# A change to a kernel

A Trainium2 kernel in raw Bass. Each change is traced through the code before it is run; then its result is given, and at the end why.

## The inputs

From the reference program:

~~~python
D_MODEL = 1024
BATCH = 1
SEQ = 256
DEPTH = 2
PLE_DIM = 256
SC_WIDTH = 512
SC_CONV = 3
GLA_HEADS = 4
GLA_DK = 64
GLA_DV = 128
GLA_GATE_RANK = 16
GLA_TAU = 16.0
GLA_CHUNK = 64
MLA_HEADS = 4
MLA_NOPE = 128
MLA_ROPE = 64
MLA_V = 128
MLA_Q_RANK = 256
MLA_KV_RANK = 128
ROPE_THETA = 10000.0
Q_BLOCK = 128
N_GROUPS = 8
EXPERTS_PER_GROUP = 8
N_EXPERTS = N_GROUPS * EXPERTS_PER_GROUP
TOP_K = 2
EXPERT_HIDDEN = 256
MOE_BLOCK = 128
DN_ALPHA = (2 * DEPTH) ** 0.25
DN_BETA = (8 * DEPTH) ** -0.25
LN_EPS = 1e-5
RMS_EPS = 1e-6
GLA_QK = GLA_HEADS * GLA_DK
GLA_VW = GLA_HEADS * GLA_DV
MLA_QK = MLA_NOPE + MLA_ROPE
MLA_VW = MLA_HEADS * MLA_V
IN_SPLIT_SIZES = (SC_WIDTH, SC_WIDTH, SC_WIDTH,
                  GLA_QK, GLA_QK, GLA_VW, GLA_GATE_RANK, GLA_VW,
                  MLA_Q_RANK, MLA_KV_RANK, MLA_ROPE,
                  D_MODEL, D_MODEL, D_MODEL)
BR_WIDTH = SC_WIDTH + GLA_VW + MLA_VW
kernel_name = "hybrid_conv_gla_mla_hmoe_deepnorm"
~~~

The reference program's inputs, by name, type and shape:

~~~text
x: float32 [1, 256, 1024]
p: float32 [2, 1, 256, 256]
positions: int32 [1, 256]
ln0_g: float32 [1024]
ln0_b: float32 [1024]
w_in: float32 [2, 1024, 6608]
w_conv: float32 [2, 3, 512]
w_gla_gate: float32 [2, 16, 256]
b_gla_gate: float32 [2, 256]
gla_norm_g: float32 [2, 128]
mla_q_norm_g: float32 [2, 256]
mla_kv_norm_g: float32 [2, 128]
w_uq: float32 [2, 256, 768]
w_ukv: float32 [2, 128, 1024]
w_br: float32 [2, 1536, 1024]
w_o: float32 [2, 1024, 1024]
ln1_g: float32 [2, 1024]
ln1_b: float32 [2, 1024]
w_grp: float32 [2, 1024, 8]
b_grp: float32 [2, 8]
w_exp: float32 [2, 1024, 8, 8]
b_exp: float32 [2, 8, 8]
w_gate: float32 [2, 64, 1024, 256]
w_up: float32 [2, 64, 1024, 256]
w_down: float32 [2, 64, 256, 1024]
ln2_g: float32 [2, 1024]
ln2_b: float32 [2, 1024]
w_ple_gate: float32 [2, 1024, 1024]
b_ple_gate: float32 [2, 1024]
w_ple_up: float32 [2, 256, 1024]
ln3_g: float32 [2, 1024]
ln3_b: float32 [2, 1024]
~~~

## The kernel

This version passes the check below. Parts that the changes do not touch are left out, as marked.

~~~python
from contextlib import ExitStack
import numpy as np
import concourse.bass as bass
from concourse import mybir
F32 = mybir.dt.float32
I32 = mybir.dt.int32
U32 = mybir.dt.uint32
ALU = mybir.AluOpType
ACT = mybir.ActivationFunctionType
AX = mybir.AxisListType
D, SEQ, DEPTH, PLE = 1024, 256, 2, 256
T, K = SEQ // 128, D // 128
SC, GH, DK, DV, LR, CH = 512, 4, 64, 128, 16, 64
TAU = 16.0
MH, NOPE, ROPE, MV, QR, KVR = 4, 128, 64, 128, 256, 128
NG, EPG, NE, HID = 8, 8, 64, 256
# ... lines 17 to 19 left out
NLG = NG + NE
# ... lines 21 to 27 left out
C_GATE = C_LAT + LAT
RING = 12
SLOT = 2048
GROUPS = NE // 4
OVER = 16
ALLG = GROUPS + OVER // 4
ROUND = 2
# ... lines 35 to 38 left out
BROW = {"a": 0, "b": 1, "c": 2}
# ... lines 40 to 48 left out
assert len(JOBS) % 4 == 0
JOBS_OF = [len([j for j in JOBS[p::4] if j != "none"]) for p in range(4)]
UNITS = ["lat0", "lat1", "gr0", "gr1", "gqk0", "gqk1", "gv0", "gv1", "uq", "ukv", "ab0", "ab1", "ac0", "ac1",
# ... lines 52 to 54 left out
        UNITS += [f"gate_{_b}{_h}0", f"gate_{_b}{_h}1", f"wbr_{_b}{_h}"]
UNITS += ["wo_0", "wo_1", "wo_2", "wo_3", "ln1"]
MOE0 = len(UNITS)
MOE_UNITS = ALLG * 12
TAIL = ["p", "pup", "pgw0", "pgw1", "pgw2", "pgw3", "bple", "ln2", "ln3"]
# ... lines 60 to 66 stand in the diff
    order, last, landings, over_landings, layers = list(range(RING)), {}, {}, {}, []
    last[order[-1]], landings[order[-1]] = 0, 1
    for L in range(DEPTH):
        r = [order[(MOE0 + i) % RING] for i in range(RING)]
        gate = [[EARLY + j for j in range(4)], [r[6], LATE, r[7], r[8]]]
        up = [[EARLY + 4, EARLY + 5, r[0], r[1]], [r[9], r[10], SIG, MERGED]]
        down = [r[2:6], [r[11], XSLOT, r[4], r[5]]]
        slots = [order[q % RING] for q in range(MOE0)]
        for s in range(ALLG):
            slots += gate[s % 2] + up[s % 2] + down[s % 2]
        slots += [r[0], r[1], r[2], r[3], r[6], r[7], r[8], r[9], r[10]]
        prev, land, over = [], [], []
        for i in range(RING, SLOTS):
            last[i] = None
        for q, slot in enumerate(slots):
            prev.append(last.get(slot))
            last[slot] = 1 + L * PER_LAYER + q
            table = over_landings if MOE0 + 12 * MID <= q < MOE0 + 12 * (MID + OVERG) else landings
            table[slot] = table.get(slot, 0) + 1
            land.append(landings.get(slot, 0))
            over.append(over_landings.get(slot, 0))
        carried = order[-1]
        order = [r[4], r[5], r[11], r[0], r[1], r[2], r[3], r[6], r[7], r[8], r[9], r[10]]
        layers.append(dict(slots=slots, prev=prev, land=land, over=over, carried=carried))
# ... lines 91 to 98 stand in the diff
        def sb(name, shape, dt=F32):
            return ctx.enter_context(nc.sbuf_tensor(name, shape, dt))
        def sem(name):
            return ctx.enter_context(nc.semaphore(name))
        ring = sb("ring", [128, RING, SLOT])
        x = sb("x", [128, T, D])
        xT = sb("xT", [128, K, SEQ])
        ident = sb("ident", [128, 128])
        gmask = sb("gmask", [128, 128], I32)
        smask = sb("smask", [128, 128])
        tri = sb("tri", [128, 128])
        ones = sb("ones", [128, 128])
        iota = sb("iota", [128, NE])
        iota32m = sb("iota32m", [128, 7])
        cos = sb("cos", [128, T, ROPE // 2])
        sin = sb("sin", [128, T, ROPE // 2])
        pads = sb("pads", [128, 2560])
# ... lines 116 to 129 stand in the diff
        mv = sb("mv", [128, T, 2])
        rstd = sb("rstd", [128, T])
        NS = 19592
        S = sb("scratch", [128, NS])
        used = [0]
        def area(n):
            o = used[0]
            used[0] += n
            assert used[0] <= NS, used[0]
# ... lines 139 to 149 left out
        merged = v2(oM, K, SEQ)
# ... lines 151 to 183 left out
        assert used[0] == slot0 + 8 * SLOT
# ... lines 185 to 189 left out
        ybT = v2(oK, GH, SEQ)
# ... lines 191 to 196 left out
        glrT = za[0:LR, 0, :]
        gmask_f = qk[:, 0, 0:128]
        used[0] = 0
        Pw = [v2(area(256), T, 128) for _ in range(2)]
        NR = 4 * (ALLG + 1)
        rankx = v2(area(T * NR), T, NR)
        wx = v2(area(T * NR), T, NR)
        nov = v2(area(NE), NE)
        cum = v2(area(NE), NE)
        ov = v2(area(4 * OVER), 4, OVER)
# ... lines 207 to 213 stand in the diff
        PwT = pads[:, 1792:2048]
        Psel = [pads[:, 2048 + 256 * i:2304 + 256 * i].rearrange("p (t n) -> p t n", t=T) for i in range(2)]
        lg = pads[:, 1024:1168].rearrange("p (t n) -> p t n", t=T)
        rt = pads[:, 1168:1296].rearrange("p (t n) -> p t n", t=T)
        asg = pads[:, 1296:1424].rearrange("p (t n) -> p t n", t=T)
        alpha_ident = pads[:, 1424:1552]
        big = [pads[:, 1024 * i:1024 * i + 1024].rearrange("p (a b) -> p a b", a=OVER) for i in range(2)]
        oe = sb("oe", [128, OVER + 1], I32)
        idx = sb("idx", [128, 4, 8], U32)
# ... lines 223 to 226 left out
        ps = ctx.enter_context(nc.psum_tensor("ps", [128, 8, 512], F32))
        full = [sem(f"job_full{p}") for p in range(4)]
        free = [sem(f"job_free{p}") for p in range(4)]
        landed = [sem(f"landed{i}") for i in range(SLOTS)]
        over_landed = [sem(f"over_landed{i}") for i in range(SLOTS)]
        ring_free = sem("ring_free")
# ... lines 233 to 249 left out
        P_ready, gathered, xg_a, xg_d = sem("P_ready"), sem("gathered"), sem("xg_by_act"), sem("xg_by_dve")
        pwt_full, pwt_ready = sem("pwt_full"), sem("pwt_ready")
        h_full, silu_ready, h_ready = sem("h_full"), sem("silu_ready"), sem("h_ready")
        ht_full, ht_ready = sem("ht_full"), sem("ht_ready")
        y_full, y_ready = sem("y_full"), sem("y_ready")
        combined = sem("combined")
# ... lines 256 to 259 left out
        def bank(p, i=0):
# ... lines 261 to 280 left out
        def slot_ap(i):
            if i < RING:
                return ring[:, i, :]
            if i == XSLOT:
                return x.rearrange("p t d -> p (t d)")
            o = slot0 + SLOT * (i - RING)
            return S[:, o:o + SLOT]
        def unit(name, L):
            return slot_ap(PLAN[L]["slots"][unit_pos(name)])
        def wait_unit(eng, name, L):
            q = unit_pos(name)
            eng.wait_ge(landed[PLAN[L]["slots"][q]], 16 * PLAN[L]["land"][q])
        def wait_ln3(eng, L):
            if L:
                wait_unit(eng, "ln3", L - 1)
            else:
                eng.wait_ge(landed[PLAN[0]["carried"]], 16)
        def once(eng, name, L):
            eng.wait_ge(ev[name], L + 1)
        def alone(eng):
            eng.sem_inc(passed, 1)
        class Chain:
            def __init__(self, eng, s):
                self.eng, self.s, self.base, self.c = eng, s, 0, 0
            def link(self, ins):
                self.c += 1
                ins.then_inc(self.s, 1)
                self.eng.wait_ge(self.s, self.base + self.c)
        def xT_turn(L, rnd, t):
            return 6 * L + 2 * rnd + t + 1
        def power(L, what, t=0):
# ... lines 312 to 315 left out
        def _(sp):
            def issue(q, L, src, dst):
                wait_slot(q, L)
                sp.dma_start(dst, src).then_inc(landed[PLAN[L]["slots"][q]], 16)
            def wait_slot(q, L):
                slot, prev = PLAN[L]["slots"][q], PLAN[L]["prev"][q]
                if prev is not None:
                    sp.wait_ge(ring_free, prev + 1)
# ... lines 324 to 326 left out
                elif slot == SIG:
                    sp.wait_ge(sig_used, 4 * L + 4)
                elif slot == MERGED:
                    sp.wait_ge(ring_free, 1 + L * PER_LAYER + unit_pos("wo_3") + 1)
                elif slot >= RING:
                    reader = unit_pos("wbr_b1" if slot == LATE else "gate_c11")
                    sp.wait_ge(ring_free, 1 + L * PER_LAYER + reader + 1)
# ... lines 334 to 338 left out
            def small_loads(L):
                sp.wait_ge(x_ready, 6 * L + 1)
                sp.dma_start(wlr[:, :, :], a["w_in"][L:L + 1, :, C_LR:C_LR + LR]
                               .rearrange("l (k p) n -> p (l k) n", p=128)).then_inc(small, 16)
                sp.dma_start(wgg[:, :], a["w_gla_gate"][L:L + 1, :, :].rearrange("l r n -> (l r) n")).then_inc(small, 16)
                sp.dma_start(gnorm[:, :], a["gla_norm_g"][L:L + 1, :].to_broadcast([128, DV])).then_inc(small, 16)
                sp.dma_start(vec[0:12, :], a["w_conv"][L:L + 1, :, :].rearrange("l k (t p) -> (l k t) p", p=128)).then_inc(small, 16)
                sp.dma_start(vec[12:14, :], a["b_gla_gate"][L:L + 1, :].rearrange("l (t p) -> (l t) p", p=128)).then_inc(small, 16)
                sp.dma_start(vec[14:16, :], a["mla_q_norm_g"][L:L + 1, :].rearrange("l (t p) -> (l t) p", p=128)).then_inc(small, 16)
                sp.dma_start(vec[16:17, :], a["mla_kv_norm_g"][L:L + 1, :]).then_inc(small, 16)
                sp.dma_start(wr[:, :, 0:NG], a["w_grp"][L:L + 1, :, :].rearrange("l (k p) n -> p (l k) n", p=128)).then_inc(small, 16)
                sp.dma_start(wr[:, :, NG:NLG], a["w_exp"][L:L + 1, :, :].rearrange("l (k p) n -> p (l k) n", p=128)).then_inc(small, 16)
                sp.dma_start(br[:, 0:NG], a["b_grp"][L:L + 1, :].to_broadcast([128, NG])).then_inc(small, 16)
                sp.dma_start(br[:, NG:NLG], a["b_exp"][L:L + 1, :].to_broadcast([128, NE])).then_inc(small, 16)
# ... lines 353 to 356 left out
            sp.wait_ge(pre[0], 16)
            for L in range(DEPTH):
                for q, name in enumerate(UNITS):
# ... lines 360 to 369 left out
                    elif name.startswith("gate_"):
                        c0 = C_GATE + D * BROW[name[5]] + 512 * int(name[6])
                        rows_unit(q, L, a["w_in"], 512 * int(name[7]), 4, c0, 512)
# ... lines 373 to 376 left out
                    elif name == "ln1":
                        issue(q, L, a["ln1"][L:L + 1, :, :].rearrange("l g d -> l (g d)")
                              .to_broadcast([128, 2 * D]), slot_ap(PLAN[L]["slots"][q]))
                def load(q, n, experts, arrived, step=None):
                    slot, w = PLAN[L]["slots"][q + n], (a["w_gate"], a["w_up"], a["w_down"])[n // 4]
                    if step is None:
                        wait_slot(q + n, L)
                    else:
                        sp.wait_ge(ring_free, step + (PLAN[L]["prev"][q + n] + 1))
                    alone(sp)
                    src = w[bass.ds(experts[n % 4], 1), :, :]
                    src = src.rearrange("e (p k) n -> p (e k n)", k=K) if n < 8 else \
                        src.rearrange("e (p c) n -> p (e c n)", c=2)
                    sp.dma_start(slot_ap(slot), src).then_inc(arrived[slot], 16)
                def load_group(q, experts, arrived, step=None, part=range(12)):
                    for n in part:
                        load(q, n, experts, arrived, step)
                def experts_of(s, g=None):
                    if g is None:
# ... lines 396 to 411 stand in the diff
                with sp.If(n_over > 0):
                    once(sp, "table_ready", L)
                    alone(sp)
                    with sp.Fori(0, OVERG // 2) as g:
                        for uu in range(2):
                            es = [sp.value_load(oe[0:1, bass.ds(g * 8 + (4 * uu + j), 1)], min_val=0, max_val=NE - 1)
                                  for j in range(4)]
                            load_group(MOE0 + 12 * (MID + uu), [e + L * NE for e in es], over_landed, g * 24)
                with sp.Else():
# ... lines 421 to 428 stand in the diff
                        issue(q, L, a[name][L:L + 1, :, :].rearrange("l g d -> l (g d)")
                              .to_broadcast([128, 2 * D]), slot_ap(PLAN[L]["slots"][q]))
                    elif name == "p":
                        rows_unit(q, L, a["p"], 0, T, 0, PLE)
# ... lines 433 to 436 left out
                    elif name == "bple":
                        issue(q, L, a["b_ple_gate"][L:L + 1, :].to_broadcast([128, D]),
                              slot_ap(PLAN[L]["slots"][q])[:, 0:D])
            for t in range(T):
                sp.wait_ge(xfinal, xT_turn(DEPTH, 0, t))
                sp.dma_start(a["out"][0, 128 * t:128 * t + 128, :], x[:, t, :]).then_inc(out_done, 16)
            sp.wait_ge(out_done, 16 * T)
        @block.gpsimd
        def _(pool):
            for sm in (*free, x_ready):
                pool.sem_inc(sm, 1)
# ... lines 448 to 453 left out
            pool.memset(ident[:, :], 0.0).then_inc(pool_chain, 1)
            pool.wait_ge(pool_chain, 1)
            pool.affine_select(out=ident[:, :], in_=ident[:, :], compare_op=ALU.not_equal, fill=1.0, base=0,
# ... lines 457 to 477 left out
            def rsqrt(out, ms, eps, n):
                pool.tensor_scalar(out, ms, eps, None, ALU.add).then_inc(eps_added, 1)
                pool.wait_ge(eps_added, n)
                pool.tensor_tensor(out, out, minus_half[:, 0:out.shape[1]], ALU.pow).then_inc(power_out, 1)
# ... lines 482 to 486 left out
            for L in range(DEPTH):
# ... lines 488 to 491 left out
                for i in range(3):
                    for t in range(T):
                        rsqrt_of_norm(L, f"ln{i + 1}", t, 6 * L + 2 * i + t + 3)
                    if i == 1 and L + 1 < DEPTH:
                        for t in range(T):
                            wait_full(pool, f"acc{t}", L)
                        pool.memset(pads[:, :], 0.0).then_inc(pads_zero, 1)
        @block.tensor
        def _(pe):
            mm = pe.matmul
# ... lines 502 to 505 left out
            def fm(name, units, L, nk=K, rhs=None, m_of=None):
# ... lines 507 to 512 left out
                for m in range(4):
                    for k in range(nk):
                        ins = mm(out[:, m * SEQ:m * SEQ + SEQ], w[k // per][:, k % per, m * 128:m * 128 + 128],
# ... lines 516 to 520 left out
            def tm_tile(name, units, L, ncols, t):
# ... lines 522 to 526 left out
                for k in range(K):
                    ins = mm(half(name, t)[:, 0:ncols], xT[:, k, 128 * t:128 * t + 128], w[k // 4][:, k % 4, :],
                             start=(k == 0), stop=(k == K - 1))
# ... lines 530 to 538 left out
            def pe_release(n):
                pending[0] += n
            def flush(ins):
                if pending[0]:
                    ins.then_inc(ring_free, pending[0])
# ... lines 544 to 550 stand in the diff
                    start_job(name, L)
                    if n == 0:
                        pe.wait_ge(x_ready, xT_turn(L, rnd, t) + 1)
                    for kk in range(4):
                        k = 4 * n + kk
                        ins = pe.transpose(half(name, 0)[:, kk * 128:kk * 128 + 128],
                                           x[:, t, k * 128:k * 128 + 128], ident[:, :])
# ... lines 558 to 563 left out
            def tm_quarter(name, unit_names, lhsT, L, t, n, between=None):
                start_job(name, L)
                for k in range(K):
# ... lines 567 to 569 left out
                    ins = mm(half(name, 0), lhsT[:, k, 128 * t:128 * t + 128], w[:, k % 2, n * 512:n * 512 + 512],
                             start=(k == 0), stop=(k == K - 1))
                    if k == 0:
                        flush(ins)
                    if between is not None and k == K // 2 - 1:
# ... lines 575 to 578 left out
            pe.transpose(ps[:, 6, 0:16], ln0rows, ident[0:16, 0:16]).then_inc(ln0_full, 1)
            keep_clock(half("xT0_lo", 0).rearrange("p (a n) -> p a n", a=4), IDLE["first LayerNorm"])
            transposes_of_x("xT", 0, 0, 0)
            for L in range(DEPTH):
# ... lines 583 to 628 left out
                first = True
                for h in range(MH):
                    for k in range(2):
                        ins = mm(pair("qn")[:, h * SEQ:h * SEQ + SEQ], wuq[:, k, h, 0:NOPE], cqT[:, k, :],
                                 start=(k == 0), stop=(k == 1))
                        if first:
                            flush(ins)
                            first = False
# ... lines 637 to 798 left out
                def begin_acc(t):
                    start_job(f"acc{t}", L)
                    pe.wait_ge(xfinal, xT_turn(L, 1, t))
                    for n in range(2):
                        ins = mm(half(f"acc{t}", n), alpha_ident, x[:, t, 512 * n:512 * n + 512],
# ... lines 804 to 807 left out
                once(pe, "alpha_ready", L)
# ... lines 809 to 811 left out
                keep_clock(ps[:, 7, :].rearrange("p (a n) -> p a n", a=4), IDLE["second tile"])
# ... lines 813 to 815 left out
                keep_clock(half("rank", 1).rearrange("p (a n) -> p a n", a=4), IDLE["router"])
                once(pe, "asg_ready", L)
                r = half("rank", 0)
                pe_release(1)
                flush(mm(r[:, 0:NE], tri[:, :], asg[:, 0, :], start=True, stop=True))
                mm(r[:, NE:2 * NE], tri[:, :], asg[:, 1, :], start=True, stop=False)
                mm(r[:, NE:2 * NE], ones[:, :], asg[:, 0, :], start=False, stop=True)
                mm(r[:, 2 * NE:3 * NE], ones[:, :], asg[:, 0, :], start=True, stop=False)
                ins = mm(r[:, 2 * NE:3 * NE], ones[:, :], asg[:, 1, :], start=False, stop=True)
                end_job("rank", ins)
                wait_read(pe, "logit1", L)
# ... lines 827 to 888 stand in the diff
                    if ends:
# ... lines 890 to 911 stand in the diff
                    pin = unit("p", L)[:, 0:T * PLE].rearrange("p (t n) -> p t n", t=T)
                    for i in range(2):
                        for t in range(T):
# ... lines 915 to 925 stand in the diff
                    w = unit("pup", L).rearrange("p (k n) -> p k n", k=2)
                    for k in range(2):
                        ins = mm(half(f"pu{n}", t), pT[:, k, 128 * t:128 * t + 128],
                                 w[:, k, n * 512:n * 512 + 512], start=(k == 0), stop=(k == 1))
                    if t == T - 1:
# ... lines 931 to 951 left out
        def _(act):
            ch = Chain(act, act_chain)
            link = ch.link
            def done(name, ins):
# ... lines 956 to 964 left out
            act.dma_start(slot_ap(PLAN[0]["carried"]), a["ln0"].rearrange("g d -> (g d)").unsqueeze(0).to_broadcast([128, 2 * D])
                          ).then_inc(landed[PLAN[0]["carried"]], 16)
# ... lines 967 to 979 left out
            for L in range(DEPTH):
# ... lines 981 to 1032 left out
                for t in range(T):
                    for h in range(GH):
                        i = 40 + 4 * t + h
                        ins = act.activation(junk[:, 4 * t + h, :], half("glao", t)[:, h * 128:h * 128 + 128], ACT.Square,
                                             scale=DV ** -0.5, accum_out=st[:, i:i + 1])
# ... lines 1038 to 1040 left out
                once(act, "ya_ready", L)
                for b in BRANCHES:
                    for h in range(2):
# ... lines 1044 to 1049 left out
                        done(name, act.activation(sig[n % 2].rearrange("p a n -> p (a n)"), pair(name), ACT.Sigmoid))
# ... lines 1051 to 1053 left out
                act.mul(alpha_ident, ident[:, :], ALPHA).then_inc(ev["alpha_ready"], 1)
                xT_low("x1T", L, 0, vecT[:, 17:33])
                def permuted(t):
                    wait_full(act, f"logit{t}", L)
                    act.wait_ge(xfinal, xT_turn(L, 1, t))
                    return act.copy(xT[:, :, 128 * t:128 * t + 128], x[:, t, :].rearrange("p (q k) -> p k q", k=K))
                xT_low("x1T", L, 1, vecT[:, 17:33])
                permuted(0)
                permuted(1).then_inc(ev["xp_ready"], 1)
                once(act, "gmax_ready", L)
                for t in range(T):
                    ins = act.activation(rt[:, t, 40:48], lg[:, t, 0:NG], ACT.Exp, bias=rt[:, t, 16:17],
                                         accum_out=rt[:, t, 17:18])
# ... lines 1067 to 1095 stand in the diff
                copy_out("pu1", L, pus[:, 1, :, :].rearrange("p t n -> p (t n)"), pair("pu1"))
                xT_low("x2T", L, 1, vecT[:, 33:49])
                for t in range(T):
                    for n in range(2):
                        if (t, n) == (1, 1) and L + 1 < DEPTH:
# ... lines 1101 to 1104 left out
        def _(dve):
            ch = Chain(dve, dve_chain)
            link = ch.link
            def done(name, ins):
# ... lines 1109 to 1145 left out
            dve.tensor_copy(lnT[:, :], ps[:, 6, 0:16]).then_inc(lnT_ready, 1)
# ... lines 1147 to 1168 left out
            for L in range(DEPTH):
# ... lines 1170 to 1218 left out
                last = bcum.rearrange("p i (c n) -> p i c n", c=4)[:, :, :, 63]
# ... lines 1220 to 1410 left out
                for t in range(T):
                    dve.tensor_scalar(wx[:, t, 0:NE], iota[:, :], rt[:, t, 25:26], rt[:, t, 23:24], ALU.is_equal, ALU.mult)
# ... lines 1413 to 1415 left out
                link(dve.tensor_tensor(wx[:, :, 0:NE], wx[:, :, 0:NE], big[0][:, 0:2, :], ALU.add))
                wait_full(dve, "rank", L)
                rk = half("rank", 0)
                dve.scalar_tensor_tensor(rankx[:, :, 0:NE], rk[:, 0:2 * NE].rearrange("p (t e) -> p t e", t=2), 1.0,
                                         asg, ALU.add, ALU.mult)
                ins = dve.tensor_copy(cnt, rk[:, 2 * NE:3 * NE])
                done("rank", ins)
                wait_read(dve, "rank", L)
                dve.memset(rankx[:, :, NE + OVER:NR], -1.0)
                dve.memset(wx[:, :, NE + OVER:NR], 0.0)
                link(dve.tensor_scalar(rankx[:, :, 0:NE], rankx[:, :, 0:NE], 1.0, None, ALU.subtract))
                def build_P(col, pb):
                    iota_b = iota[:, 0:32].unsqueeze(1).to_broadcast([128, 4, 32])
                    for t in range(T):
                        o = Psel[pb][:, t, :].rearrange("p (j r) -> p j r", j=4)
                        ins = dve.tensor_tensor(o, rankx[:, t, col].unsqueeze(2).to_broadcast([128, 4, 32]), iota_b,
                                                ALU.is_equal)
                    link(ins)
                    for t in range(T):
                        ins = dve.tensor_tensor(Pw[pb][:, t, :].rearrange("p (j r) -> p j r", j=4),
                                                Psel[pb][:, t, :].rearrange("p (j r) -> p j r", j=4),
# ... lines 1437 to 1442 stand in the diff
                link(dve.tensor_reduce(cum[:, 0:1], nov, AX.X, ALU.add))
                signal("over_ready", dve.tensor_copy(oe[:, OVER:OVER + 1], cum[:, 0:1]))
                def table():
                    i16 = iota[:, 0:OVER].unsqueeze(2).to_broadcast([128, OVER, NE])
                    def over_e(ap):
                        return ap.unsqueeze(1).to_broadcast([128, OVER, NE])
                    link(dve.tensor_tensor_scan(cum, ones[:, 0:NE], nov, 0.0, ALU.mult, ALU.add))
# ... lines 1450 to 1453 left out
                    link(dve.tensor_tensor(ov[:, 2, :], iota[:, 0:OVER], ov[:, 1, :], ALU.subtract))
                    link(dve.tensor_scalar(ov[:, 2, :], ov[:, 2, :], 1.0, 32.0, ALU.add, ALU.mult))
                    signal("table_ready", dve.tensor_scalar(oe[:, 0:OVER], ov[:, 0, :], float(NE - 1), None, ALU.min))
                    link(dve.tensor_tensor(big[0], over_e(iota[:, :]),
                                           ov[:, 0, :].unsqueeze(2).to_broadcast([128, OVER, NE]), ALU.is_equal))
                    for t in range(T):
                        link(dve.tensor_tensor(big[1], big[0], over_e(rankx[:, t, 0:NE]), ALU.mult))
                        link(dve.tensor_reduce(rankx[:, t, NE:NE + OVER], big[1], AX.X, ALU.add))
                        dve.tensor_tensor(rankx[:, t, NE:NE + OVER], rankx[:, t, NE:NE + OVER], ov[:, 2, :],
# ... lines 1463 to 1486 stand in the diff
                    dve.wait_ge(combined, L * (ALLG - 1) + MID)
                    table()
                    alone(dve)
# ... lines 1490 to 1497 stand in the diff
                    for sm, n in ((P_ready, 1), (xg_d, 1), (pwt_ready, 1), (h_ready, 1), (dve_chain, OVER_LINKS)):
                        dve.sem_inc(sm, n * OVERG)
# ... lines 1500 to 1508 stand in the diff
                        link(dve.bn_stats(st6[:, t, h, :], half(f"acc{t}", h)))
                    moments(t)
                for t in range(T):
                    dve.wait_ge(power_out, power(L, "ln2", t))
# ... lines 1513 to 1516 left out
                    dve.sem_inc(free[job(f"acc{t}")[0]], 1)
# ... lines 1518 to 1524 left out
                def ple(t, n):
                    o, name = slice(512 * n, 512 * n + 512), f"pg{t}{n}"
                    wait_full(dve, name, L)
                    done(name, dve.tensor_tensor(pgs[:, n, t, :], half(name, 0), unit("bple", L)[:, o], ALU.add))
# ... lines 1529 to 1532 left out
                last = L + 1 == DEPTH
# ... lines 1534 to 1573 left out
~~~

## The check

Each version is built for the chip and then run in the instruction-level simulator with its race detector on. The run must end, and the outputs must be finite and agree with the reference within bounds. A version can fail by a data race, a semaphore race, a deadlock, NaN or inf, wrong values, a read of memory that it has not written, or a refusal by the build. The simulator fills memory that was never written with NaN and refuses most reads of bytes that still belong to an earlier tile.

## Change 1, to the kernel above

~~~diff
--- before.py
+++ after.py
@@ -60,7 +60,7 @@
 TAIL0 = MOE0 + MOE_UNITS
 PER_LAYER = TAIL0 + len(TAIL)
 OVERG = OVER // 4
-MID = GROUPS - ROUND
+MID = GROUPS // 2
 SIG, MERGED, EARLY, LATE, XSLOT = RING + 1, RING, RING + 2, RING + 8, RING + 9
 SLOTS = RING + 10
 def plan():
@@ -91,8 +91,10 @@
     return layers
 PLAN = plan()
 SMALL_LOADS = 14
-IDLE = {"first LayerNorm": 6, "second tile": 1, "router": 2, "first P": 1, "hidden": 4, "second LayerNorm": 6}
+IDLE = {"first LayerNorm": 6, "second tile": 1, "router": 2, "first P": 1, "last up": 8, "second LayerNorm": 6}
 ROUND_LINKS, OVER_LINKS, TABLE_LINKS = ROUND, 1, 15
+SECTIONS = ((0, 0), (MID, MID + OVERG))
+PAIRS = (MID - 2) // 2
 def build(nc, a):
     ctx = ExitStack()
     with ctx:
@@ -116,14 +118,15 @@
         qpad = pads[:, 0:1024].rearrange("p (h n) -> p h n", h=GH)
         ATm = pads[:, 1024:2048].rearrange("p (t h n) -> p t h n", t=T, h=GH)
         krp = pads[:, 2048:2560].rearrange("p (t i n) -> p t i n", t=T, i=2)
-        wlr = sb("wlr", [128, K, LR])
-        wgg = sb("wgg", [LR, GH * DK])
-        gnorm = sb("gnorm", [128, DV])
-        vec = sb("vec", [65, 128])
+        mats = sb("mats", [128, 1288])
+        wlr = mats[:, 0:128].rearrange("p (k n) -> p k n", k=K)
+        gnorm = mats[:, 128:256]
+        wr = mats[:, 256:832].rearrange("p (k n) -> p k n", k=K)
+        br = mats[:, 832:904]
+        wgg = mats[0:LR, 904:1160]
+        vec = mats[0:65, 1160:1288]
         vecT = sb("vecT", [128, 65])
         lnT = sb("lnT", [128, 16])
-        wr = sb("wr", [128, K, NLG])
-        br = sb("br", [128, NLG])
         st = sb("st", [128, 64])
         minus_half = sb("minus_half", [128, 8])
         st6 = sb("st6", [128, T, 2, 6])
@@ -207,7 +210,7 @@
         cnt = v2(area(NE), NE)
         assert used[0] <= slot0
         xgT = pads[:, 0:1024].rearrange("p (k n) -> p k n", k=K)
-        ysb = pads[:, 0:1024]
+        ysb = mats[:, 0:1024]
         silu = pads[:, 1024:1280]
         hperm = pads[:, 1280:1536].rearrange("p (c n) -> p c n", c=2)
         hT = pads[:, 1536:1792].rearrange("p (c n) -> p c n", c=2)
@@ -396,16 +399,19 @@
                         return [L * NE + 4 * s + j for j in range(4)]
                     return [g * 8 + (L * NE + 4 * s + j) for j in range(4)]
                 GATE_UP, DOWN_LO, DOWN_HI = range(8), range(8, 10), range(10, 12)
-                load_group(MOE0, experts_of(0), landed)
-                load_group(MOE0 + 12, experts_of(1), landed, None, GATE_UP)
-                load_group(MOE0 + 12, experts_of(1), landed, None, DOWN_LO)
-                with sp.Fori(0, (MID - 2) // 2) as g:
-                    for uu in range(2):
-                        two, one = 2 + uu, 1 + uu
-                        load_group(MOE0 + 12 * two, experts_of(two, g), landed, g * 24, GATE_UP)
-                        load_group(MOE0 + 12 * one, experts_of(one, g), landed, g * 24, DOWN_HI)
-                        load_group(MOE0 + 12 * two, experts_of(two, g), landed, g * 24, DOWN_LO)
-                load_group(MOE0 + 12 * (MID - 1), experts_of(MID - 1), landed, None, DOWN_HI)
+                def load_section(m, s, pairs):
+                    load_group(MOE0 + 12 * s, experts_of(m), landed)
+                    load_group(MOE0 + 12 * (s + 1), experts_of(m + 1), landed, None, GATE_UP)
+                    load_group(MOE0 + 12 * (s + 1), experts_of(m + 1), landed, None, DOWN_LO)
+                    with sp.Fori(0, pairs) as g:
+                        for uu in range(2):
+                            two, one = 2 + uu, 1 + uu
+                            load_group(MOE0 + 12 * (s + two), experts_of(m + two, g), landed, g * 24, GATE_UP)
+                            load_group(MOE0 + 12 * (s + one), experts_of(m + one, g), landed, g * 24, DOWN_HI)
+                            load_group(MOE0 + 12 * (s + two), experts_of(m + two, g), landed, g * 24, DOWN_LO)
+                    done = 2 * pairs + 1
+                    load_group(MOE0 + 12 * (s + done), experts_of(m + done), landed, None, DOWN_HI)
+                load_section(*SECTIONS[0], PAIRS)
                 once(sp, "over_ready", L)
                 alone(sp)
                 n_over = sp.value_load(oe[0:1, OVER:OVER + 1], min_val=0, max_val=OVER)
@@ -421,8 +427,9 @@
                     sp.sem_inc(ring_free, 12 * OVERG)
                     for q in range(MOE0 + 12 * MID, MOE0 + 12 * (MID + OVERG)):
                         sp.sem_inc(over_landed[PLAN[L]["slots"][q]], 16)
-                for s in range(MID, GROUPS):
-                    load_group(MOE0 + 12 * (s + OVERG), experts_of(s), landed)
+                load_section(*SECTIONS[1], PAIRS - 1)
+                for m in range(GROUPS - 2, GROUPS):
+                    load_group(MOE0 + 12 * (m + OVERG), experts_of(m), landed)
                 for i, name in enumerate(TAIL):
                     q = TAIL0 + i
                     if name in ("ln2", "ln3"):
@@ -544,7 +551,7 @@
                     pending[0] = 0
             def keep_clock(out, n):
                 for _ in range(n):
-                    mm(out, ident[:, :], ident[:, :].unsqueeze(1).to_broadcast([128, 4, 128]), start=True, stop=True)
+                    mm(out, ident[:, :], ident[:, :].unsqueeze(1).to_broadcast([128, out.shape[1], 128]), start=True, stop=True)
             def transposes_of_x(prefix, rnd, L, t):
                 for n, part in enumerate(("lo", "hi")):
                     name = f"{prefix}{t}_{part}"
@@ -827,62 +834,68 @@
                 wait_read(pe, "rank", L)
                 keep_clock(ps[:, 0, :].rearrange("p (a n) -> p a n", a=4), IDLE["first P"])
                 once(pe, "xp_ready", L)
-                def group(s, pb, p_count, q0, arrived, count, step=0, idle=0, ends=False, beside=None):
-                    def wslot(n):
-                        q = q0 + n
-                        turn = 16 * PLAN[L][count][q]
-                        slot = PLAN[L]["slots"][q]
-                        pe.wait_ge(arrived[slot], turn if isinstance(step, int) else step * (16 if n < 10 else 32) + turn)
-                        return slot_ap(slot)
-                    pe.wait_ge(P_ready, p_count)
+                def slot_of(s, n, arrived, count, step):
+                    q = MOE0 + 12 * s + n
+                    turn = 16 * PLAN[L][count][q]
+                    slot = PLAN[L]["slots"][q]
+                    pe.wait_ge(arrived[slot], turn if isinstance(step, int) else step * (16 if n < 10 else 32) + turn)
+                    return slot_ap(slot)
+                def gather(c, pb):
+                    pe.wait_ge(P_ready, c)
                     for k in range(K):
                         for t in range(T):
                             ins = mm(ps[:, k // 4, (k % 4) * 128:(k % 4) * 128 + 128], xT[:, k, 128 * t:128 * t + 128],
                                      Psel[pb][:, t, :], start=(t == 0), stop=(t == T - 1))
                     ins.then_inc(gathered, 1)
-                    for t in range(T):
-                        ins = pe.transpose(ps[:, 3, 256 + 128 * t:384 + 128 * t], Pw[pb][:, t, :], ident[:, :])
-                    ins.then_inc(pwt_full, 1)
-                    pe.wait_ge(xg_a, s + 1)
-                    pe.wait_ge(xg_d, s + 1)
+                def gather_taken(c):
+                    pe.wait_ge(xg_a, c)
+                    pe.wait_ge(xg_d, c)
+                def gate_up(s, arrived, count, step=0, first=False, idle=0):
                     for i in range(2):
-                        w = [wslot(4 * i + j).rearrange("p (k n) -> p k n", k=K) for j in range(4)]
+                        w = [slot_of(s, 4 * i + j, arrived, count, step).rearrange("p (k n) -> p k n", k=K)
+                             for j in range(4)]
                         for k in range(K):
                             for j in range(4):
                                 ins = mm(ps[32 * j:32 * j + 32, 2, i * 256:i * 256 + 256],
                                          xgT[:, k, 32 * j:32 * j + 32], w[j][:, k, :],
                                          start=(k == 0), stop=(k == K - 1))
+                                if i == 0 and k == 0 and j == 0 and not first:
+                                    ins.then_inc(ring_free, 1)
                                 if i == 1 and k == K - 1 and j == 2:
                                     ins.then_inc(ring_free, 3)
                         if i == 0:
                             ins.then_inc(ring_free, 4)
+                            keep_clock(ps[:, 3, 0:256].rearrange("p (a n) -> p a n", a=2), idle)
                     ins.then_inc(h_full, 1)
-                    pe.wait_ge(h_ready, s + 1)
-                    for c in range(2):
-                        ins = pe.transpose(ps[:, 3, 128 * c:128 * c + 128], hperm[:, c, :], ident[:, :])
-                        if c == 0:
+                def hidden_transposes(c, pb):
+                    pe.wait_ge(h_ready, c)
+                    for cc in range(2):
+                        ins = pe.transpose(ps[:, 3, 128 * cc:128 * cc + 128], hperm[:, cc, :], ident[:, :])
+                        if cc == 0:
                             ins.then_inc(ring_free, 1)
                     ins.then_inc(ht_full, 1)
-                    keep_clock(ps[:, 0, :].rearrange("p (a n) -> p a n", a=4), idle)
-                    pe.wait_ge(ht_ready, s + 1)
-                    w = [wslot(8 + j).rearrange("p (c n) -> p c n", c=2) for j in range(4)]
+                    for t in range(T):
+                        ins = pe.transpose(ps[:, 3, 256 + 128 * t:384 + 128 * t], Pw[pb][:, t, :], ident[:, :])
+                    ins.then_inc(pwt_full, 1)
+                def down(s, c, arrived, count, step=0):
+                    pe.wait_ge(ht_ready, c)
+                    w = [slot_of(s, 8 + j, arrived, count, step).rearrange("p (c n) -> p c n", c=2) for j in range(4)]
                     for n in range(2):
-                        for c in range(2):
+                        for cc in range(2):
                             for j in range(4):
-                                ins = mm(ps[32 * j:32 * j + 32, n, :], hT[:, c, 32 * j:32 * j + 32],
-                                         w[j][:, c, n * 512:n * 512 + 512], start=(c == 0), stop=(c == 1))
-                                if n == 1 and c == 1 and j == 2:
+                                ins = mm(ps[32 * j:32 * j + 32, n, :], hT[:, cc, 32 * j:32 * j + 32],
+                                         w[j][:, cc, n * 512:n * 512 + 512], start=(cc == 0), stop=(cc == 1))
+                                if n == 1 and cc == 1 and j == 2:
                                     ins.then_inc(ring_free, 3)
                     ins.then_inc(y_full, 1)
-                    pe.wait_ge(pwt_ready, s + 1)
-                    if beside is not None:
-                        beside()
-                    pe.wait_ge(y_ready, s + 1)
+                def combine(c, alone_behind=False, ends=False):
+                    pe.wait_ge(y_ready, c)
+                    pe.wait_ge(pwt_ready, c)
                     for t in range(T):
                         for n in range(2):
                             ins = mm(half(f"acc{t}", n), PwT[:, 128 * t:128 * t + 128],
                                      ysb[:, n * 512:n * 512 + 512], start=False, stop=True, skip_group_check=True)
-                            if t == 0 and n == 0:
+                            if alone_behind and t == 0 and n == 0:
                                 ins.then_inc(ring_free, 1)
                         if t == 0 and ends:
                             end_job("acc0", ins)
@@ -890,22 +903,6 @@
                         end_job("acc1", ins)
                     else:
                         ins.then_inc(combined, 1)
-                with pe.Fori(0, MID // 2) as g:
-                    for uu in range(2):
-                        group(g * 2 + (L * ALLG + uu), uu, g * 2 + (L * ALLG + uu + 1), MOE0 + 12 * uu,
-                              landed, "land", step=g)
-                once(pe, "over_ready", L)
-                alone(pe)
-                n_over = pe.value_load(oe[0:1, OVER:OVER + 1], min_val=0, max_val=OVER)
-                with pe.If(n_over > 0):
-                    with pe.Fori(0, OVERG // 2) as g:
-                        for uu in range(2):
-                            group(g * 2 + (L * ALLG + MID + uu), 1, g * 2 + (L * ALLG + MID + uu + 2),
-                                  MOE0 + 12 * (MID + uu), over_landed, "over", step=g)
-                with pe.Else():
-                    pe.drain()
-                    for sm in (gathered, pwt_full, h_full, ht_full, y_full, combined):
-                        pe.sem_inc(sm, OVERG)
                 def p_transposes():
                     start_job("pTr", L)
                     wait_unit(pe, "p", L)
@@ -915,11 +912,47 @@
                             o = i * SEQ + t * 128
                             ins = pe.transpose(pair("pTr")[:, o:o + 128], pin[:, t, i * 128:i * 128 + 128], ident[:, :])
                     end_job("pTr", ins)
-                for m in range(MID, GROUPS - 1):
-                    group(L * ALLG + m + OVERG, m % 2, L * ALLG + m + OVERG + 1, MOE0 + 12 * (m + OVERG), landed, "land")
-                m = GROUPS - 1
-                group(L * ALLG + m + OVERG, m % 2, L * ALLG + m + OVERG + 1, MOE0 + 12 * (m + OVERG), landed, "land",
-                      idle=IDLE["hidden"], ends=True, beside=p_transposes)
+                def section(s0, ends):
+                    c0 = L * ALLG + s0
+                    def turn(uu, c, step, idle=0):
+                        gather(c + 2, (uu + 1) % 2)
+                        hidden_transposes(c + 1, uu % 2)
+                        gather_taken(c + 2)
+                        down(s0 + uu, c + 1, landed, "land", step)
+                        gate_up(s0 + uu + 1, landed, "land", step, idle=idle)
+                        combine(c + 1)
+                    gather(c0 + 1, 0)
+                    gather_taken(c0 + 1)
+                    gate_up(s0, landed, "land", first=True)
+                    with pe.Fori(0, PAIRS) as g:
+                        for uu in range(2):
+                            turn(uu, g * 2 + (c0 + uu), g)
+                    turn(MID - 2, c0 + MID - 2, 0, IDLE["last up"] if ends else 0)
+                    hidden_transposes(c0 + MID, 1)
+                    down(s0 + MID - 1, c0 + MID, landed, "land")
+                    if ends:
+                        pe.wait_ge(pwt_ready, c0 + MID)
+                        p_transposes()
+                    combine(c0 + MID, True, ends)
+                section(0, False)
+                once(pe, "over_ready", L)
+                alone(pe)
+                n_over = pe.value_load(oe[0:1, OVER:OVER + 1], min_val=0, max_val=OVER)
+                with pe.If(n_over > 0):
+                    with pe.Fori(0, OVERG // 2) as g:
+                        for uu in range(2):
+                            c = g * 2 + (L * ALLG + MID + uu + 1)
+                            gather(c, 0)
+                            gather_taken(c)
+                            gate_up(MID + uu, over_landed, "over", g, first=True)
+                            hidden_transposes(c, 0)
+                            down(MID + uu, c, over_landed, "over", g)
+                            combine(c, True)
+                with pe.Else():
+                    pe.drain()
+                    for sm in (gathered, pwt_full, h_full, ht_full, y_full, combined):
+                        pe.sem_inc(sm, OVERG)
+                section(MID + OVERG, True)
                 def ple_up(n, t):
                     if t == 0:
                         start_job(f"pu{n}", L)
@@ -1067,29 +1100,45 @@
                 ins.then_inc(ev["gexp_ready"], 1)
                 once(act, "dtop_ready", L)
                 act.activation(rt[:, :, 19:20], rt[:, :, 18:19], ACT.Exp).then_inc(ev["etop_ready"], 1)
-                def group(s):
-                    act.wait_ge(gathered, s + 1)
+                def take_gather(c):
+                    act.wait_ge(gathered, c)
                     act.copy(xgT[:, 0:4, :].rearrange("p k n -> p (k n)"), ps[:, 0, :]).then_inc(xg_a, 1)
-                    act.wait_ge(h_full, s + 1)
+                def take_silu(c):
+                    act.wait_ge(h_full, c)
                     act.activation(silu, ps[:, 2, 0:256], ACT.Silu).then_inc(silu_ready, 1)
-                    act.wait_ge(ht_full, s + 1)
+                def take_hidden(c):
+                    act.wait_ge(ht_full, c)
                     act.copy(hT.rearrange("p c n -> p (c n)"), ps[:, 3, 0:256]).then_inc(ht_ready, 1)
-                    act.wait_ge(y_full, s + 1)
+                def take_down(c):
+                    act.wait_ge(y_full, c)
                     act.copy(ysb, ps[:, 0:2, :].rearrange("p a n -> p (a n)")).then_inc(y_ready, 1)
-                with act.Fori(0, MID) as g:
-                    group(g + L * ALLG)
+                def section(s0):
+                    c0 = L * ALLG + s0
+                    take_gather(c0 + 1)
+                    with act.Fori(0, MID - 1) as g:
+                        take_silu(g + (c0 + 1))
+                        take_gather(g + (c0 + 2))
+                        take_hidden(g + (c0 + 1))
+                        take_down(g + (c0 + 1))
+                    take_silu(c0 + MID)
+                    take_hidden(c0 + MID)
+                    take_down(c0 + MID)
+                section(0)
                 once(act, "over_ready", L)
                 alone(act)
                 n_over = act.value_load(oe[0:1, OVER:OVER + 1], min_val=0, max_val=OVER)
                 with act.If(n_over > 0):
                     with act.Fori(0, OVERG) as g:
-                        group(g + (L * ALLG + MID))
+                        c = g + (L * ALLG + MID + 1)
+                        take_gather(c)
+                        take_silu(c)
+                        take_hidden(c)
+                        take_down(c)
                 with act.Else():
                     act.drain()
                     for sm in (xg_a, silu_ready, ht_ready, y_ready):
                         act.sem_inc(sm, OVERG)
-                for m in range(MID, GROUPS):
-                    group(L * ALLG + m + OVERG)
+                section(MID + OVERG)
                 copy_out("pTr", L, pT.rearrange("p a n -> p (a n)"), pair("pTr")[:, 0:512])
                 copy_out("pu0", L, pus[:, 0, :, :].rearrange("p t n -> p (t n)"), pair("pu0"))
                 xT_low("x2T", L, 0, vecT[:, 33:49])
@@ -1437,6 +1486,7 @@
                                                 wx[:, t, col].unsqueeze(2).to_broadcast([128, 4, 32]), ALU.mult)
                     ins.then_inc(P_ready, 1)
                 build_P(slice(0, 4), 0)
+                build_P(slice(4, 8), 1)
                 link(dve.tensor_scalar(nov, cnt, 32.0, None, ALU.is_gt))
                 for m in range(2, 8):
                     link(dve.scalar_tensor_tensor(nov, cnt, 32.0 * m, nov, ALU.is_gt, ALU.add))
@@ -1463,24 +1513,38 @@
                                           ALU.subtract)
                         link(dve.tensor_tensor(big[1], big[0], over_e(wx[:, t, 0:NE]), ALU.mult))
                         link(dve.tensor_reduce(wx[:, t, NE:NE + OVER], big[1], AX.X, ALU.add))
-                def group(s, next_P):
-                    dve.wait_ge(gathered, s + 1)
+                def take_gather(c):
+                    dve.wait_ge(gathered, c)
                     dve.tensor_copy(xgT[:, 4:8, :].rearrange("p k n -> p (k n)"), ps[:, 1, :]).then_inc(xg_d, 1)
-                    dve.wait_ge(pwt_full, s + 1)
-                    dve.tensor_copy(PwT, ps[:, 3, 256:512]).then_inc(pwt_ready, 1)
-                    dve.wait_ge(silu_ready, s + 1)
+                def take_hidden(c):
+                    dve.wait_ge(silu_ready, c)
                     dve.tensor_tensor(hperm.rearrange("p c q -> p q c"), silu.rearrange("p (q c) -> p q c", c=2),
                                       ps[:, 2, 256:512].rearrange("p (q c) -> p q c", c=2), ALU.mult).then_inc(h_ready, 1)
-                    next_P()
+                def take_PwT(c):
+                    dve.wait_ge(pwt_full, c)
+                    dve.tensor_copy(PwT, ps[:, 3, 256:512]).then_inc(pwt_ready, 1)
+                def section(s0, m0):
+                    c0 = L * ALLG + s0
+                    take_gather(c0 + 1)
+                    begun = ch.base + ch.c
+                    alone(dve)
+                    with dve.Fori(0, PAIRS) as g:
+                        ch.base, ch.c = g * ROUND_LINKS + begun, 0
+                        for uu in range(ROUND):
+                            c = g * ROUND + (c0 + uu + 1)
+                            take_hidden(c)
+                            take_gather(c + 1)
+                            take_PwT(c)
+                            build_P(bass.ds(g * (4 * ROUND) + 4 * (m0 + uu + 2), 4), uu)
+                        assert ch.c == ROUND_LINKS
+                    ch.base, ch.c = begun + PAIRS * ROUND_LINKS, 0
+                    take_hidden(c0 + MID - 1)
+                    take_gather(c0 + MID)
+                    take_PwT(c0 + MID - 1)
+                    take_hidden(c0 + MID)
+                    take_PwT(c0 + MID)
+                section(0, 0)
                 start = ch.base + ch.c
-                alone(dve)
-                with dve.Fori(0, MID // ROUND) as g:
-                    ch.base, ch.c = g * ROUND_LINKS + start, 0
-                    for uu in range(ROUND):
-                        group(g * ROUND + (L * ALLG + uu),
-                              lambda: build_P(bass.ds(g * (4 * ROUND) + 4 * (uu + 1), 4), (uu + 1) % 2))
-                    assert ch.c == ROUND_LINKS
-                start += (MID // ROUND) * ROUND_LINKS
                 n_over = dve.value_load(oe[0:1, OVER:OVER + 1], min_val=0, max_val=OVER)
                 with dve.If(n_over > 0):
                     ch.base, ch.c = start, 0
@@ -1490,8 +1554,11 @@
                     assert ch.c == TABLE_LINKS
                     with dve.Fori(0, OVERG) as g:
                         ch.base, ch.c = g * OVER_LINKS + (start + TABLE_LINKS), 0
-                        build_P(bass.ds(g * 4 + NE, 4), 1)
-                        group(g + (L * ALLG + MID), lambda: None)
+                        c = g + (L * ALLG + MID + 1)
+                        build_P(bass.ds(g * 4 + NE, 4), 0)
+                        take_gather(c)
+                        take_hidden(c)
+                        take_PwT(c)
                         assert ch.c == OVER_LINKS
                 with dve.Else():
                     dve.drain()
@@ -1500,9 +1567,9 @@
                     dve.sem_inc(dve_chain, TABLE_LINKS)
                     dve.sem_inc(ev["table_ready"], 1)
                 ch.base, ch.c = start + TABLE_LINKS + OVERG * OVER_LINKS, 0
-                for m in range(MID, GROUPS):
-                    next_P = (lambda: build_P(slice(4 * m + 4, 4 * m + 8), (m + 1) % 2)) if m + 1 < GROUPS else (lambda: None)
-                    group(L * ALLG + m + OVERG, next_P)
+                build_P(slice(4 * MID, 4 * MID + 4), 0)
+                build_P(slice(4 * MID + 4, 4 * MID + 8), 1)
+                section(MID + OVERG, MID)
                 for t in range(T):
                     wait_full(dve, f"acc{t}", L)
                     for h in range(2):
~~~

### Trace

1. Hunks in order.
 - MID goes from GROUPS-ROUND = 14 to GROUPS//2 = 8, which moves the overflow units in `plan()`.
 - IDLE, SECTIONS = ((0,0),(8,12)) and PAIRS = 3.
 - wlr, gnorm, wr, br, wgg and vec become views of `mats` [128,1288].
 - `ysb` moves from pads[0:1024] to mats[0:1024].
 - SP: `load_section` runs twice around the overflow `If`.
 - PE: `keep_clock` width; the group is split into gather, gate_up, hidden_transposes, down and combine, pipelined by one group. Banks 0-3; semaphores gathered, h_full, ht_full, pwt_full, y_full, combined, ring_free.
 - ACT: the same split. DVE: the same split, with build_P two groups ahead.

2. Space. The old tensors took 128+256+128+128+576+72 = 1288 floats per partition, since a tensor reserves its bytes on all partitions. `mats` is 1288 floats, so nothing grows. View widths: wlr 128, gnorm 128, wr 8*72 = 576 ending at 832, br 72 ending at 904, wgg 256 ending at 1160, vec 128 ending at 1288. They fit and do not overlap.

3. `ysb` aliases wlr, gnorm, wr, br and part of wgg. Does a small load collide? The loads of layer L+1 write wlr, wr and br, and `small_loads(L)` waits `x_ready >= 6*L+1`. For L=1 that is 7, after six increments per layer plus the initial pool one; `xT_turn` = 6L+2rnd+t+1 gives L=0 rnd=2 t=1 as 6. The value 7 therefore needs all six x events of layer 0, the last of which follow LayerNorm 3, after acc1 and every combine that read ysb. In layer 0, wr and br are read by the router before asg, and rank precedes the groups. ACT's first ysb write waits y_full, behind gathered and P_ready, which follow DVE's br reads and PE's router matmuls in order (PE's matmuls complete in order). wlr, gnorm and wgg serve the branches, earlier still. If small_loads(1) is placed before the MoE loads, the x_ready wait still guards it. `vec` stays outside ysb. This closes.

4. P buffers. DVE builds P0 into pb 0 and P1 into pb 1 before the loop. P_ready counts c = group+1. PE `gather(c, pb)`: gather(c0+1,0), then turn(uu=0) gathers c0+2 from Psel[1], turn(uu=1) gathers c0+3 from Psel[0]. In the DVE loop trip g=0, uu=0: take_hidden(c0+1), take_gather(c0+2), take_PwT(c0+1), then build_P(group 2, pb 0). Psel[0] was read by gather c0+1, and Pw[0] by the transposes raising pwt_full c0+1; both have been waited for. uu=1: build_P(group 3, pb 1) after gathered c0+3 and pwt_full c0+2, while Psel[1] was read by gather c0+2. Last trip g=2, uu=1: builds group 4*2*2+4*3 = column 28 = group 7. Section 0 builds groups 2..7, six builds, so P_ready is 8 in all. Good.

5. Section tail. DVE: take_hidden(c0+7), take_gather(c0+8), take_PwT(c0+7), take_hidden(c0+8), take_PwT(c0+8). PE: turn(6) gathers c0+8 from Psel[1], hidden_transposes(c0+7, pb 0), then hidden_transposes(c0+8, 1). Parity agrees: group 7 is in pb 1. Second-section builds into pb 0 and 1 come after the final pwt waits.

6. `Psel` on pads 2048:2560 and P links. Does `build_P` give one link? It shows one link(ins), so two per trip = ROUND_LINKS = 2. The first `for t` instruction is covered by in-order completion of the second, as before. The extra build before `nov` adds one link to ch.c, and `begun` reads that. The OVER path: `begun+PAIRS*2` leads to `start`; then TABLE_LINKS and OVERG*1, and the Else branch adds both counts. After it `ch.base` = start+15+4 and two builds add two links. Consistent.

7. Overflow P buffers: all use pb 0. build_P(g) is followed by take_gather, take_hidden, take_PwT, so the next build waits gathered and pwt_full of this group. PE uses gather(c,0) and hidden_transposes(c,0). P_ready: in If, c = L*20+8+1. In Else DVE adds 4. `dve.wait_ge(combined, L*(ALLG-1)+MID)`: combined increments per section: section 0 runs 8, overflow 4, section 1 runs 8 with the last replaced by end_job, so 19 per layer = ALLG-1. Section 0 gives 8 = MID. Good. The table uses big = pads[0:2048], which now covers xgT, silu, hperm, hT and PwT; all readers are done once combined reaches 8, since the last combine reads PwT and follows the downs that read hT. The gather of the first overflow waits P_ready, after the table.

8. PSUM bank 0/1. In turn: gather(c+2) writes banks 0-1. Their previous use is the down of group c, read by ACT's take_down. PE order: turn c's combine waits y_ready(c+1) before the next turn's gather(c+3), so the ysb copy out of banks 0-1 is finished. Then gather_taken(c+2) waits xg_a and xg_d before down writes banks 0-1. Good. Does xgT get overwritten too early? ACT's take_gather(c0+2) waits gathered, which PE raises after gate_up of the previous group, whose matmuls complete earlier in order. Good.

9. Bank 2: gate_up(s+1) writes bank 2 after hidden_transposes(c+1) waited h_ready(c+1), whose DVE multiply follows silu_ready, so both reads are over. silu: ACT's next write waits h_full(c+2), which comes after h_ready(c+1). Good. hperm: DVE writes it after silu_ready(c+2), after the transposes of c+1 in PE order. Good.

10. Bank 3 is shared: hidden transposes at columns 0:256, Pw transposes at 256:512, and keep_clock in 0:256. ht_full is raised after the two hidden transposes, and PE then goes on to write `ps[:, 3, 256 + 128 * t:...]` in the same bank 3. ACT on ht_full performs `act.copy(hT..., ps[:, 3, 0:256])`. Is anything between? The lines are `ins.then_inc(ht_full, 1)` followed directly by `for t in range(T): ins = pe.transpose(ps[:, 3, 256 + 128 * t:384 + 128 * t], Pw[pb]...)`. No wait intervenes. The Trainium skill's PSUM page states that a TensorE write and a ScalarE read in one bank and quadrant at once raise a collision even at disjoint columns.

11. Did the earlier order separate them? There the Pw transposes preceded the gather wait and the whole gate and up run, so ACT's ht_full read could not meet them. DVE's read of 256:512 was followed by transposes into 0:256 only after h_ready, which DVE raised after its PwT copy. In the new order, a second pair appears: DVE's take_PwT reads bank 3 on pwt_full while ACT may still be copying 0:256 on ht_full; nothing orders ACT's copy and DVE's. Both are on the first group.

12. Could timing alone keep them apart? ht_full fires at completion of the second hidden transpose; the next two transposes are already queued and run back to back for 128 columns each, while ACT starts after its semaphore wait. No semaphore orders them, so a detector that judges by order sees the pair on every schedule. Whether it judges by bank or by bytes decides it: the bytes are disjoint (0:256 against 256:512). The task counts a bank conflict among races.

13. keep_clock with idle=8 writes 0:256 of bank 3 in the last turn, in gate_up after down, which waited ht_ready, so ACT's read is done. DVE's PwT read, released by pwt_full(c+1), has no wait before keep_clock: pwt_ready is awaited only in `combine`. This is another same-bank pair, DVE read against PE write.

14. Ring counts. Per turn: hidden 1, down 3, gate_up 1+4+3; total 12 in steady state. First gate_up 7, last combine 1: a section sums to 8*12. But order: the gate_up `not first` increment stands for the previous group's twelfth unit, after down's matmuls. Good. SP loads in order gate/up(2), down-hi(1), down-lo(2); prev for them follows `g*24`. down(s) needs DOWN_HI before gate_up(s+1), while SP issues gate_up(s+1), then DOWN_HI(s). DOWN_HI slots r[4], r[5] for odd groups, and their previous readers are the even group's down, which is earlier in PE order. The gate/up loads of s+1 need only slots freed by s-1 and older. No cycle appears.

15. Ranking: the bank 3 overlap is the only unordered access found, met in the first group of layer 0 by PE against ACT. Forecast: a bank conflict in PSUM bank 3, reported as a data race, ahead of any value or hang fault.

Verdict before the run: it fails with a data race (chance of passing: 30 in 100).

### Result

The version failed with a data race.

~~~text
PsumBankConflict: PSUM bank conflict (core 0): Activation READ(ps) and the earlier PE WRITE(ps) both use PSUM bank 3, partitions 0-31, and nothing orders them: the earlier instruction is PE instruction #789 and engine Activation is only synchronized with PE instructions through #787.
Prior Instruction I-3275 :  PE Matmult out=[dt.float32@ps_set+1920:[[4096, 128], [1, 128]]] in=[dt.float32@ident_set:[[128, 128], [1, 128]], dt.float32@scratch_set+128:[[19592, 128], [1, 128]]] start_tensor_calc=True stop_tensor_calc=True is_transpose=True tile_size=(128, 128) tile_position=(0, 0)  update:S[pwt_full]++1
Current Instruction I-6993 : ACT TensorCopy wait:S[ht_full]>=R[Activation_tmp_6984] out=[dt.float32@pads_set+1536:[[2560, 128], [1, 256]]] in=[dt.float32@ps_set+1536:[[4096, 128], [1, 256]]]  update:S[ht_ready]++1
~~~

## Trying a fix

Steps 10 and 11 found this: PE #789 is the second `Pw` transpose, #787 the last hidden transpose signalled by `ht_full`. A repair must order ACT's bank 3 read before the `Pw` transposes, hence also before DVE's read. Step 13's `keep_clock` pair needs its own cure: bank 2.

~~~diff
--- before.py
+++ after.py
@@ -866,5 +866,5 @@
                         if i == 0:
                             ins.then_inc(ring_free, 4)
-                            keep_clock(ps[:, 3, 0:256].rearrange("p (a n) -> p a n", a=2), idle)
+                            keep_clock(ps[:, 2, 256:512].rearrange("p (a n) -> p a n", a=2), idle)
                     ins.then_inc(h_full, 1)
                 def hidden_transposes(c, pb):
@@ -875,4 +875,5 @@
                             ins.then_inc(ring_free, 1)
                     ins.then_inc(ht_full, 1)
+                    pe.wait_ge(ht_ready, c)
                     for t in range(T):
                         ins = pe.transpose(ps[:, 3, 256 + 128 * t:384 + 128 * t], Pw[pb][:, t, :], ident[:, :])
~~~

ACT's copy now precedes the `Pw` transposes, and `pwt_full` carries that order to DVE. ACT needs only the already issued gather first, so the wait closes no cycle. The idle matmuls overwrite bank 2 columns that the up matmuls start afresh, after `h_ready` covered its readers. No count or space changes. A hidden fault in the ring counts or left-out lines remains the main risk. Chance of passing: 77 in 100.

The patched version passed the check.

The run confirms that the two hunks together cure the reported fault; the patched version was not run on a chip. The try's "must order" names one cure: the rule asks only that the accesses be ordered, in either direction, or kept to different banks or partition quadrants. The wait gives up the overlap of the `Pw` transposes with ACT's copy of `hT`, and `hT` is now awaited before `gather_taken` in a turn. The pipeline is kept. The `keep_clock` hunk removes step 13's pair by the printed order, but no run tested it alone.

## Why change 1 failed

The rule comes from the message: two engines may not use one PSUM bank in the same partitions (a 32-partition quadrant, here 0-31) unordered, even at disjoint columns. Before the change the `Pw` transposes came ahead of the gate and up matmuls, so ACT's waits on `h_full` and `ht_full` put its read after them, and PE's wait on `ht_ready` put the next group's `Pw` transposes after that read.

A chip can be harmed too: the Trainium skill's PSUM page says such overlap is not arbitrated, raises `PSUM_COLLISION` and mostly gives colliding readers wrong data, read against read included. The semaphores that release ACT's copy and DVE's `PwT` copy rise only two transposes apart.

The trace in hindsight. Step 10 decided it, with the right pair and lines.

Three phrases are false, all harmless. Step 3: "the last of which follow LayerNorm 3". By `xT_turn` and PE's `x_ready` wait of `xT_turn(L, rnd, t) + 1`, the value 7 belongs to round 2, tile 1 of layer 0, the output of LayerNorm 2; LayerNorm 3's tiles take 8 and 9. LayerNorm 2 already follows `acc1` and every combine, so the guard holds. Step 13: "pwt_ready is awaited only in `combine`". It is also awaited under `if ends` before `p_transposes()`, though that wait lies after the `keep_clock` matmuls and closes nothing there. Step 15: "the only unordered access found". Steps 11 and 13 had found two more.

The result settles step 12's doubt: the checker judges by bank, since the bytes are disjoint. The pairs of steps 11 and 13, ACT against DVE and `keep_clock` against DVE, are real in the printed order and the message does not name them; the patched version removes both. The counts of steps 2, 4, 7 and 14 hold on recount: 1288 floats, column 28, 19 `combined` increments per layer, 96 ring releases per section. Step 3 rests on left-out lines for what increments `x_ready`.

To carry over. When a change moves a PE write to just behind an instruction that releases another engine's read of the same PSUM bank and partition quadrant, look for a wait, direct or through a chain of waits, that puts the write after that read has completed, even where the columns are disjoint.
